# A change to a kernel

A Trainium2 kernel in Tile for eight cores. Each change is traced through the code before it is run; then its result is given, and at the end why.

## The inputs

From the reference program:

~~~python
D_MODEL = 1024
BATCH = 1
SEQ = 2048
DEPTH = 1
CHUNK = 64
N_HEADS_TOTAL = 16
HEAD_DIM = D_MODEL // N_HEADS_TOTAL
N_HEADS_A = 4
LEFT_CHUNKS = 8
BAND = (LEFT_CHUNKS + 1) * CHUNK
MAX_REL = 128
N_HEADS_B = 4
Q_BLOCK = 128
N_HEADS_C = 8
DECAY_LORA = D_MODEL // 16
AAA_LORA = D_MODEL // 16
GATE_LORA = D_MODEL // 8
WIDTH_A = N_HEADS_A * HEAD_DIM
WIDTH_B = N_HEADS_B * HEAD_DIM
WIDTH_C = N_HEADS_C * HEAD_DIM
MIX_WIDTH = WIDTH_A + WIDTH_B + WIDTH_C
COLS_A = 3 * WIDTH_A
COLS_B = 3 * WIDTH_B + N_HEADS_B
COLS_C = 3 * WIDTH_C + DECAY_LORA + AAA_LORA + GATE_LORA
IN_COLS = COLS_A + COLS_B + COLS_C
C_SPLITS = [int(s) for s in np.cumsum([WIDTH_C, WIDTH_C, WIDTH_C, DECAY_LORA, AAA_LORA])]
D_FF = ((8 * D_MODEL // 3 + 127) // 128) * 128
CONV_W = 3
RMS_EPS = 1e-6
LNX_EPS = 64e-5
NEG_INF = -1e30
kernel_name = "hybrid_chunked_fox_rwkv7_convglu"
_drawn_inputs = setup_float32
def setup_float32(seed: int = 0) -> dict:
    key = jax.random.key(0)
    ks = iter(jax.random.split(key, 32))
    nrm = lambda shape, s: jax.random.normal(next(ks), shape, jnp.float32) * s
    L = DEPTH
    return {
        "x": jax.random.normal(next(ks), (BATCH, SEQ, D_MODEL), jnp.float32),
        "mix_norm_g": 1.0 + nrm((L, D_MODEL), 0.02),
        "w_in": nrm((L, D_MODEL, IN_COLS), D_MODEL ** -0.5),
        "q_norm_a": 1.0 + nrm((L, HEAD_DIM), 0.02),
        "k_norm_a": 1.0 + nrm((L, HEAD_DIM), 0.02),
        "rel_bias": nrm((L, N_HEADS_A, 2 * MAX_REL + 1), 0.5),
        "q_norm_b": 1.0 + nrm((L, HEAD_DIM), 0.02),
        "k_norm_b": 1.0 + nrm((L, HEAD_DIM), 0.02),
        "forget_bias": 3.0 + nrm((L, N_HEADS_B), 0.5),
        "shift_mu": jax.random.uniform(next(ks), (L, COLS_C), jnp.float32),
        "w0": -2.0 + nrm((L, WIDTH_C), 0.5),
        "w2": nrm((L, DECAY_LORA, WIDTH_C), 0.5 * DECAY_LORA ** -0.5),
        "a0": nrm((L, WIDTH_C), 0.1),
        "a2": nrm((L, AAA_LORA, WIDTH_C), AAA_LORA ** -0.5),
        "g2": nrm((L, GATE_LORA, WIDTH_C), GATE_LORA ** -0.5),
        "k_k": 0.85 + nrm((L, N_HEADS_C, HEAD_DIM), 0.05),
        "k_a": 1.0 + nrm((L, N_HEADS_C, HEAD_DIM), 0.05),
        "r_k": nrm((L, N_HEADS_C, HEAD_DIM), 0.1),
        "lnx_g": 1.0 + nrm((L, WIDTH_C), 0.02),
        "lnx_b": nrm((L, WIDTH_C), 0.02),
        "w_out": nrm((L, MIX_WIDTH, D_MODEL), MIX_WIDTH ** -0.5),
        "ffn_norm_g": 1.0 + nrm((L, D_MODEL), 0.02),
        "w_up": nrm((L, D_MODEL, 2 * D_FF), D_MODEL ** -0.5),
        "conv_w": nrm((L, CONV_W, D_FF), CONV_W ** -0.5),
        "conv_b": nrm((L, D_FF), 0.02),
        "w_down": nrm((L, D_FF, D_MODEL), D_FF ** -0.5),
    }
def setup_float32(seed=0):
    import zlib
    import numpy as np
    out = dict(_drawn_inputs(seed))
    spreads = {}
    factors = {'mix_norm_g': 3.333,
     'q_norm_a': 8.0,
     'k_norm_a': 8.0,
     'rel_bias': 3.243,
     'q_norm_b': 8.0,
     'k_norm_b': 8.0,
     'w2': 2.832,
     'a0': 3.545,
     'k_k': 7.831,
     'lnx_g': 8.0,
     'lnx_b': 7.6,
     'ffn_norm_g': 3.843,
     'conv_b': 5.876}
    for name, (base, spread) in spreads.items():
        noise = np.random.default_rng([zlib.crc32(name.encode()), seed]).standard_normal(out[name].shape)
        drawn = base * np.exp(spread * noise) if base else spread * noise
        out[name] = __import__('jax').numpy.asarray(drawn.astype(out[name].dtype))
    for name, factor in factors.items():
        out[name] = (out[name] * factor).astype(out[name].dtype)
    return out
def setup_inputs():
    return {k: jnp.asarray(v).astype(jnp.bfloat16) for k, v in setup_float32(0).items()}
~~~

## The kernel

This version passes the check below. Parts that the changes do not touch are left out, as marked.

~~~python
from concourse import mybir
import concourse.bass as bass
from concourse.masks import make_identity
AF = mybir.ActivationFunctionType
OP = mybir.AluOpType
AX = mybir.AxisListType
bf = mybir.dt.bfloat16
f32 = mybir.dt.float32
NEG = -1e30
GROUPS = [list(range(8))]
EIGHT = ("core_a", "core_b", "hbm")
FOUR = ("core_a", "core_b")
# ... lines 13 to 27 left out
def kernel(tc, ins, outs):
# ... lines 29 to 49 left out
    def pst(tag=None, dt=f32):
        if tag is None:
            tag = "rsorsors"[turn[0] % 8]
            turn[0] += 1
        return ps.tile([128, 512 if dt == f32 else 1024], dt, tag=tag, name="pst" + tag, bufs=TAGB[tag])
# ... lines 55 to 66 left out
    kr = at(54592, [128, 1025], bf, "kr")
# ... lines 68 to 70 left out
    rr = at(R2 + 16384, [128, 1025], bf, "rr")
# ... lines 72 to 102 left out
    pool_region = contextlib.ExitStack()
    pool_region.enter_context(tc.manual_schedule(engines={POOL}))
# ... lines 105 to 127 left out
    rows = cst.tile([128, 3, 64], bf, name="rows")
# ... lines 129 to 153 left out
    nc.gpsimd.memset(blk[0:64, 0:64], 1.0)
    nc.gpsimd.memset(blk[64:128, 64:128], 1.0)
    vf = cst.tile([128, 115], f32, name="vf")
    vo = cst.tile([128, 16], f32, name="vo")
    rkv = cst.tile([128, 2], bf, name="rkv")
    nc.vector.memset(rkv[:], 0.0)
    def fold(W, act=False):
        for kt in range(8):
            if act:
                nc.scalar.activation(W[:, kt, :], W[:, kt, :], AF.Copy, scale=vf[:, kt:kt + 1])
            else:
                nc.vector.tensor_scalar(W[:, kt, :], W[:, kt, :], vf[:, kt:kt + 1], None, op0=OP.mult)
    rTs = [cst.tile([128, 4], f32, name=f"rT{i}") for i in range(4)]
    for t_ in (rr, kr):
        nc.vector.memset(t_[:, 0:1], 0.0)
    nc.vector.memset(rinv[:, 0:1], 1.0)
    kA = at(RX, [128, T], bf, "kA")
    kB = at(RX + 4096, [128, T], bf, "kB")
    qA = at(RX + 8192, [128, DC], bf, "qA")
    qB = at(RX + 10240, [128, DC], bf, "qB")
    vAB = at(RX + 12288, [128, 16, 2, 65], bf, "vAB")
    gls = at(RX + 16448, [128, T], bf, "gls")
    yAB = at(RX + 20544, [128, 8, 128], bf, "yAB")
    XO, PO, DO = RX + 22592, RX + 26688, RX + 29760
    vt = at(RX + 30592, [128, 16, 64], bf, "vt")
    rs = at(RX + 32640, [128, 1024], bf, "rs")
    ks = at(RX + 34688, [128, 1024], bf, "ks")
    rk = at(RX + 36736, [128, 1024], bf, "rk")
    was = at(RD + 14336, [128, T], bf, "was")
    fz = cst.tile([128, 16], f32, name="fz")
    xres = cst.tile([128, 8, 258], bf, name="xres")
    def proj(out, W, c0, rhs_of):
        for kt in range(8):
            mm(out, W[:, kt, c0:c0 + 128], rhs_of(kt), start=(kt == 0), stop=(kt == 7))
# ... lines 188 to 199 stand in the diff
    def rinv_of(tb, pp):
        c0 = 512 * tb
        nc.scalar.activation(rinv[:, 1 + c0:513 + c0], pp[:], AF.Ln, scale=1.0 / 1024, bias=epsb[:, 1:2])
        nc.scalar.activation(rinv[:, 1 + c0:513 + c0], rinv[:, 1 + c0:513 + c0], AF.Exp, scale=-0.5)
    def epsm_of(tb, pp):
        nc.vector.tensor_scalar(epsm[:, 512 * tb:512 * tb + 512], pp[:], 1e-6 / 1024, 1e-12, op0=OP.mult, op1=OP.add)
    def rT_of(tb):
        c0 = 512 * tb
        pr = pst("o")
        for j in range(4):
            mm(pr[:, j:j + 1], rinv[0:1, 1 + c0 + 128 * j:129 + c0 + 128 * j], onef[0:1, 0:1], start=(j == 0), stop=(j == 3))
        nc.vector.tensor_copy(rTs[tb][:], pr[:, 0:4])
    def values(tt):
        pv = pst("s")
        for kt in range(8):
            mm(pv[:, 0:193], xT[:, kt, 16 + 128 * tt:144 + 128 * tt], Wv[:, kt, :], start=(kt == 0), stop=(kt == 7))
        sc = rTs[tt // 4][:, tt % 4:tt % 4 + 1]
        nc.scalar.activation(vt[:, tt, :], pv[:, 0:64], AF.Copy, scale=sc)
        nc.scalar.activation(vAB[:, tt, :, 0:64], pv[:, 64:192].rearrange("p (a b) -> p a b", b=64), AF.Copy, scale=sc)
        nc.scalar.activation(fz[:, tt:tt + 1], pv[:, 192:193], AF.Copy, scale=sc)
    def squares(h, dve):
        xq = at(R2, [128, 8, 1024], bf, "xq")
        for kt in range(8):
            xs = xT[:, kt, 16 + 1024 * h:1040 + 1024 * h]
            if kt in dve:
                nc.vector.tensor_tensor(xq[:, kt, :], xs, xs, op=OP.mult)
            else:
                nc.scalar.activation(xq[:, kt, :], xs, AF.Square)
        return xq
    def ss_mm(pp, xq, kt, i):
        mm(pp[:], ones[:], xq[:, kt, 512 * i:512 * i + 512], start=(kt == 0), stop=(kt == 7))
    def rk_mm(pp, kt, tb):
        mm(pp[:], Wrk[:, kt, :], xT[:, kt, 16 + 512 * tb:528 + 512 * tb], start=(kt == 0), stop=(kt == 7))
    def lora_mm():
        pw = [pst("s"), pst("s")]
        for i in range(2):
            proj(pw[i][:, 0:257], Wl, 128 * i, lambda kt: xT[:, kt, bass.ds(pid * 256 + 15, 257)])
        return pw
    def lora(pw):
        ro = rinv[:, bass.ds(pid * 256, 257)]
        for i in range(2):
            nc.vector.tensor_tensor(lown[:, i, :], pw[i][:, 0:257], ro, op=OP.mult)
            nc.vector.tensor_scalar(lsh[:, i, :], lown[:, i, 1:257], vo[:, 7 + i:8 + i], None, op0=OP.mult)
            nc.vector.scalar_tensor_tensor(lsh[:, i, :], lown[:, i, 0:256], vf[:, 15 + i:16 + i], lsh[:, i, :], op0=OP.mult, op1=OP.add)
            if i == 0:
                nc.scalar.activation(lsh[0:64, 0, :], lsh[0:64, 0, :], AF.Tanh)
            else:
                nc.scalar.activation(lsh[:, 1, :], lsh[:, 1, :], AF.Sigmoid)
    def share():
        dst = [t_[:].rearrange("p (r c) -> p r c", r=8) for t_ in (was, gls)]
        with tc.collective(replica_groups=GROUPS, shared_outs=dst, sems=2) as cc:
            n_ = [cc.remote_dma_broadcast_einops(dst[i], lsh[:, i, :], remote_sem=cc.sems[i], repeat="R p c -> S p R c") for i in range(2)]
            for i in range(2):
                cc.wait_inc(cc.sems[i], n_[i], acquire=[dst[i]])
# ... lines 254 to 261 stand in the diff
            mm(pa_[64 * hf:64 * hf + 64, :], w2s[64:128, :], was[64:128, cc0:cc0 + 512])
        nc.scalar.activation(ld[:, 4 * q:4 * q + 4, 1:129], pz[:].rearrange("p (a b) -> p a b", b=128), AF.Sigmoid, bias=vf[:, 10:11])
        nc.scalar.activation(av[:, 4 * q:4 * q + 4, :], pa_[:].rearrange("p (a b) -> p a b", b=128), AF.Sigmoid, bias=vf[:, 11:12])
    def norm_sq(pp):
        sq = at(R2 + 36864, [128, 512], bf, "sq", bufs=2)
        nc.scalar.activation(sq[:], pp[:], AF.Square)
        return sq
    def norm_mm(sq, eps_ap, tag):
        p2 = pst(tag)
        mm(p2[:], blk[:], sq[:], start=True, stop=False)
        if len(eps_ap.shape) == 4:
            eps_ap = eps_ap.rearrange("p i o t -> p i (o t)")
            mm(p2[:].rearrange("p (i t) -> p i t", t=128), blk[:], eps_ap, start=False, stop=True)
        else:
            mm(p2[:], blk[:], eps_ap, start=False, stop=True)
        return p2
    def norm_fa(p2):
        fa = at(R2 + 32768, [128, 512], f32, "fa", bufs=2)
        nc.scalar.activation(fa[:], p2[:], AF.Ln, scale=1.0 / 64)
        nc.scalar.activation(fa[:], fa[:], AF.Exp, scale=-0.5)
        return fa
    def norm_out(pp, fa, gcol, dstA, dstB):
        nc.vector.scalar_tensor_tensor(dstA, pp[0:64, :], vf[0:64, gcol:gcol + 1], fa[0:64, :], op0=OP.mult, op1=OP.mult)
        nc.vector.scalar_tensor_tensor(dstB, pp[64:128, :], vf[64:128, gcol:gcol + 1], fa[64:128, :], op0=OP.mult, op1=OP.mult)
    def k_mm(tb, tag="r"):
        pk = pst(tag)
        proj(pk[:], Wk, 0, lambda kt: xT[:, kt, 16 + 512 * tb:528 + 512 * tb])
        return pk
    def k_eps(tb):
        return epsm[:, 512 * tb:512 * tb + 512]
    def q_eps(j):
        return epsm[:].rearrange("p (i two t) -> p i two t", two=2, t=128)[:, 4 * j:4 * j + 4, bass.ds(par, 1), :]
    def k_out(tb, pk, fa):
        norm_out(pk, fa, 17, kA[0:64, 512 * tb:512 * tb + 512], kB[0:64, 512 * tb:512 * tb + 512])
    def q_mm(j, tag):
        pq = pst(tag)
        own = xT[:, :, 16:16 + T].rearrange("p k (i two t) -> p k i two t", two=2, t=128)
        for kt in range(8):
            mm(pq[:].rearrange("p (i t) -> p i t", t=128), Wq[:, kt, :],
               own[:, kt, 4 * j:4 * j + 4, bass.ds(par, 1), :].rearrange("p i o t -> p i (o t)"), start=(kt == 0), stop=(kt == 7))
        return pq
    def q_out(j, pq, fa):
        norm_out(pq, fa, 18, qA[0:64, 512 * j:512 * j + 512], qB[0:64, 512 * j:512 * j + 512])
# ... lines 305 to 323 left out
    def vmix(q):
        sl = slice(8 * q, 8 * q + 8)
        nc.gpsimd.tensor_tensor(vs1[:, sl, :], vt[:, sl, :], omr[:].unsqueeze(1).to_broadcast([128, 8, 64]), op=OP.mult)
        nc.gpsimd.tensor_tensor(vs2[:, sl, :], vt[:, sl, :], rows[:, 0:1, :].to_broadcast([128, 8, 64]), op=OP.mult)
# ... lines 328 to 345 left out
    def prep_decay(q):
        cs = slice(4 * q, 4 * q + 4)
        nc.vector.tensor_tensor_scan(cl[:, cs].rearrange("p a b -> p (a b)"), m0[:].rearrange("p a b -> p (a b)"),
                                     ld[:, cs].rearrange("p a b -> p (a b)"), 0.0, op0=OP.mult, op1=OP.add)
        nc.vector.tensor_copy(cm[:, cs], cl[:, cs, 64])
        nc.vector.tensor_tensor(cl[:, cs], cl[:, cs], cm[:, cs].unsqueeze(2).to_broadcast([128, 4, 129]), op=OP.subtract)
# ... lines 352 to 355 left out
    def prep_k2(q):
        f = slice(512 * q, 512 * q + 512)
        avf = av[:, 4 * q:4 * q + 4].rearrange("p a b -> p (a b)")
        nc.gpsimd.tensor_scalar(k2[:, f], avf, vf[:, 13:14], vo[:, 5:6], op0=OP.mult, op1=OP.add)
        nc.gpsimd.tensor_tensor(k2[:, f], k2[:, f], ks[:, f], op=OP.mult)
    def prep(q):
        cs = slice(4 * q, 4 * q + 4)
        f = slice(512 * q, 512 * q + 512)
        rn = rns[q]
        avf = av[:, cs].rearrange("p a b -> p (a b)")
        nc.vector.scalar_tensor_tensor(kq[:, f], kq[:, f], float(2.0 ** 10), rn[:], op0=OP.mult, op1=OP.mult)
        nc.vector.tensor_tensor(ksq[:, f], kq[:, f], avf, op=OP.mult)
        nc.vector.tensor_tensor(Bt[:, cs], v4(ksq, q), Pi[:, cs], op=OP.mult)
        nc.vector.tensor_tensor(AR[:, cs, 0, :], v4(kq, q), P[:, cs, 0:128], op=OP.mult)
        nc.vector.tensor_tensor(AR[:, cs, 1, :], v4(rs, q), P[:, cs, 1:129], op=OP.mult)
        nc.vector.tensor_tensor(Kt[:, cs], v4(k2, q), Pi[:, cs], op=OP.mult)
    def prep_late(q):
# ... lines 373 to 377 left out
        nc.gpsimd.tensor_tensor(rk[:, f], rs[:, f], k2[:, f], op=OP.mult)
# ... lines 379 to 387 left out
    ss = [pst("r"), pst("r")]
    prk = [pst("s"), pst("s")]
    for kt in range(8):
        for i in range(2):
            ss_mm(ss[i], xq, kt, i)
        for i in range(2):
            rk_mm(prk[i], kt, i)
    pk = [None] * 4
    rinv_of(0, ss[0])
    epsm_of(0, ss[0])
    rinv_of(1, ss[1])
    epsm_of(1, ss[1])
# ... lines 400 to 407 left out
    pk[0] = k_mm(0)
    evac_rk(0, prk[0])
    rT_of(0)
    pk[1] = k_mm(1)
    evac_rk(1, prk[1])
    rT_of(1)
    fa0 = norm_mm(norm_sq(pk[0]), k_eps(0), "r")
    xq = squares(1, (0, 2, 4, 6, 7))
    values(0)
    values(1)
    fa1 = norm_mm(norm_sq(pk[1]), k_eps(1), "r")
    k_out(0, pk[0], norm_fa(fa0))
    values(2)
    k_out(1, pk[1], norm_fa(fa1))
    values(3)
# ... lines 423 to 431 left out
    gd(out=rows[:, 0, :], in_=mu_d[bass.ds(pid * 64 + 1024, 64)].partition_broadcast(128))
    gd(out=fb[:], in_=ins["forget_bias"][0].partition_broadcast(128))
    gd(out=rows[:, 1, :], in_=ins["lnx_g"][0].partition_broadcast(128))
    gd(out=rows[:, 2, :], in_=ins["lnx_b"][0].partition_broadcast(128))
# ... lines 436 to 456 left out
    identf = cst.tile([128, 128], f32, name="identf")
    make_identity(nc, identf[:])
    level_masks((4, 8, 16))
    flip = cst.tile([128, 128], bf, name="flip")
    nc.gpsimd.memset(flip[:], 0.0)
    nc.gpsimd.affine_select(out=flip[:], in_=flip[:], compare_op=OP.not_equal, fill=1.0, base=-127, pattern=[[1, 128]], channel_multiplier=1)
    cwide = cst.tile([128, 384], bf, name="cwide")
    nc.gpsimd.memset(cwide[:], 0.0)
    nc.gpsimd.affine_select(out=cwide[:], in_=cwide[:], compare_op=OP.is_ge, fill=NEG, base=128, pattern=[[-1, 384]], channel_multiplier=1)
    maskB = cst.tile([128, 256], bf, name="maskB")
    nc.gpsimd.tensor_copy(maskB[:], cwide[:, bass.ds(par * (-128) + 128, 256)])
    nc.gpsimd.tensor_copy(fbf[:], fb[:])
    nc.gpsimd.tensor_scalar(omr[:], rows[:, 0, :], -1.0, 1.0, op0=OP.mult, op1=OP.add)
    nc.gpsimd.tensor_copy(tabr[:, 0:511], tabr[:, 511:512].to_broadcast([1, 511]))
    gd(out=ext[:], in_=tabr[:])
    bandr = cst.tile([128, 640], bf, name="bandr")
    e0 = ext[:]
    nc.gpsimd.dma_start(out=bandr[:], in_=bass.AP(e0.tensor, e0.offset, [[1, 128], [1, 640]]))
    band = cst.tile([128, 640], bf, name="band")
    biasA = cst.tile([128, 768], bf, name="biasA")
    def bias_a():
        nc.gpsimd.memset(biasA[:], NEG)
        for c0, c1 in ((0, 512), (512, 640)):
            pf = pst("s")
            mm(pf[:, 0:c1 - c0], flip[:], bandr[:, c0:c1])
            nc.scalar.activation(band[:, c0:c1], pf[:, 0:c1 - c0], AF.Copy)
        nc.gpsimd.memset(band[0:64, 576:640], NEG)
        nc.gpsimd.memset(band[64:128, 0:64], NEG)
        nc.gpsimd.tensor_copy(biasA[:, bass.ds(par * 128, 640)], band[:])
    fold(Wl)
    fold(Wq)
    ss = [pst("r"), pst("r")]
    for kt in range(8):
        for i in range(2):
# ... lines 491 to 496 stand in the diff
    share()
    prk = [pst("r"), pst("r")]
    for i in range(2):
        for kt in range(8):
            rk_mm(prk[i], kt, 2 + i)
    for i in range(2):
# ... lines 503 to 539 stand in the diff
    Kt2 = at(RD + 24704, [128, 8, 128], bf, "Kt2")
    def scales():
        nc.vector.tensor_tensor(Dl[:, 0:7], cl[:, 0:7, 128], cm[:, 1:8], op=OP.add)
        nc.vector.memset(Dl[:, 7:8], 0.0)
        cmx = cst.tile([64, 1], f32, name="cmx")
        nc.vector.tensor_copy(cmx[:], cm[64:128, 0:1])
        nc.vector.tensor_tensor(Dl[0:64, 7:8], cl[0:64, 7, 128:129], cmx[:], op=OP.add)
    def scales_exp():
        nc.scalar.activation(Dl[:], Dl[:], AF.Exp, scale=E5)
    def scales_copy():
        nc.vector.tensor_copy(D[:, 0:8], Dl[0:64, :])
        nc.vector.tensor_copy(D[:, 8:16], Dl[64:128, :])
    Atok = at(RD + 12416, [128, 16, 2, 64], bf, "Atok")
    Bneg = at(RD + 16512, [128, 16, 64], bf, "Bneg")
    Ktok = at(RD + 18560, [128, 16, 64], bf, "Ktok")
    Hh = at(RD + 20608, [64, 16, 64], bf, "Hh")
    Rh = at(RD + 22656, [64, 16, 128], bf, "Rh")
    LM = at(R2, [128, 16, 4, 128], bf, "LM")
    TT = at(R2 + 16384, [128, 16, 128], bf, "TT")
    TN = at(R2 + 20480, [128, 16, 128], bf, "TN")
    AU = at(R2 + 24576, [128, 16, 2, 64], bf, "AU")
    Gt = at(R2 + 41088, [64, 16, 64], bf, "Gt")
    Na = at(R2 + 43136, [64, 8, 64], bf, "Na")
    dD = at(RX + 30592, [64, 16, 64], bf, "dD")
    Gc = at(RX + 32640, [64, 8, 64], bf, "Gc")
    Hc = at(RX + 33664, [64, 8, 64], bf, "Hc")
    b4 = lambda m_: m_[:].unsqueeze(1).to_broadcast([128, 4, 128])
    p4 = lambda p_: p_[:].rearrange("p (a b) -> p a b", b=128)
    qof = lambda grp: (grp % 2, grp // 2)
    def tok(q, k_):
        src, dst, sgn = ((lambda c_: AR[:, c_, 0, :], Atok[:, :, 0, :], 1.0), (lambda c_: Bt2[:, c_, :], Bneg[:], -1.0),
                         (lambda c_: Kt2[:, c_, :], Ktok[:], 1.0))[k_]
        pb = pst("r", bf)
        for i in range(4):
            nc.tensor.transpose(pb[:, 128 * i:128 * i + 128], src(4 * q + i), ident[:])
        pv4 = pb[:, 0:512].rearrange("p (c h k) -> p h c k", h=2, k=64)
        for hf in range(2):
            nc.scalar.activation(dst[:, 8 * hf + 4 * q:8 * hf + 4 * q + 4], pv4[:, hf], AF.Copy, scale=sgn)
    def lm_mm(grp):
        cs = [4 * grp + i for i in range(4)]
        sl = slice(4 * grp, 4 * grp + 4)
        for j in cs:
            hs = slice(64 * (j // 8), 64 * (j // 8) + 64)
            c_ = j % 8
            pl = pst("r")
            ar = AR[hs, c_, :, :].rearrange("p a b -> p (a b)")
            mm(pl[:, 0:256], Bt[hs, c_, :], ar)
            mm(pl[:, 256:512], Kt[hs, c_, :], ar)
            lmj = LM[:, j].rearrange("p a b -> p (a b)")
            if j % 2 == 0:
                nc.vector.tensor_tensor(lmj, pl[:], lmask[:].rearrange("p a b -> p (a b)"), op=OP.mult)
            else:
                nc.scalar.activation(lmj[:, 0:256], pl[:, 0:256], AF.Copy, scale=-1.0)
                nc.scalar.activation(lmj[:, 256:512], pl[:, 256:512], AF.Copy)
                l4 = lmj.rearrange("p (a b t) -> p a b t", b=2, t=128)
                nc.gpsimd.affine_select(out=l4, in_=l4, compare_op=OP.is_ge, fill=0.0, base=-1, pattern=[[0, 2], [1, 2], [1, 128]], channel_multiplier=-1)
    def lm_fin(grp):
        cs = [4 * grp + i for i in range(4)]
        sl = slice(4 * grp, 4 * grp + 4)
        sel = nc.gpsimd.affine_select(out=LM[:, sl, 0, :], in_=LM[:, sl, 0, :], compare_op=OP.not_equal, fill=1.0, base=0, pattern=[[0, 4], [1, 128]],
                                channel_multiplier=-1)
        nc.vector.tensor_tensor(TT[:, sl], LM[:, sl, 0, :], b4(m2T), op=OP.mult)
        pb = pst("r", bf)
        for i, j in enumerate(cs):
            nc.tensor.transpose(pb[:, 128 * i:128 * i + 128], TT[:, j, :], ident[:])
        nc.scalar.activation(TN[:, sl].rearrange("p a b -> p (a b)"), pb[:, 0:512], AF.Copy)
        return sel
# ... lines 607 to 636 left out
    def fin1(grp):
        cs = [4 * grp + i for i in range(4)]
        sl = slice(4 * grp, 4 * grp + 4)
        pa_ = pst("r")
        for i, j in enumerate(cs):
            mm(pa_[:, 128 * i:128 * i + 128], TT[:, j, :], Atok[:, j].rearrange("p a b -> p (a b)"))
        nc.scalar.activation(AU[:, sl].rearrange("p a b c -> p a (b c)"), p4(pa_), AF.Copy)
    def fin2(grp):
        cs = [4 * grp + i for i in range(4)]
        sl = slice(4 * grp, 4 * grp + 4)
        pg = pst("r")
        for i, j in enumerate(cs):
            mm(pg[0:64, 64 * i:64 * i + 64], AU[:, j, 0, :], Bneg[:, j, :])
        for i, j in enumerate(cs):
            mm(pg[0:64, 256 + 64 * i:320 + 64 * i], Bneg[:, j, :], AU[:, j, 1, :], start=True, stop=False)
            mm(pg[0:64, 256 + 64 * i:320 + 64 * i], Ktok[:, j, :], Vc[:, j, :], start=False, stop=True)
        pN = pst("r")
        for p in range(2):
            j = cs[2 * p]
            mm(pN[0:64, 64 * p:64 * p + 64], Bneg[:, j, :], AU[:, j, 0, :])
        f_ = lambda t_: t_.rearrange("p a b -> p (a b)")
        nc.vector.tensor_tensor(f_(Gt[:, sl]), pg[0:64, 0:256], f_(dD[:, sl]), op=OP.add)
        nc.scalar.activation(f_(Hh[:, sl]), pg[0:64, 256:512], AF.Copy)
        nc.vector.tensor_tensor(Na[:, 2 * grp:2 * grp + 2], pN[0:64, 0:128].rearrange("p (a b) -> p a b", b=64),
                                dD[:, sl].rearrange("p (a two) b -> p a two b", two=2)[:, :, 0, :], op=OP.add)
    def pair(grp):
        pc = pst("r")
        for p in range(2):
            j = 4 * grp + 2 * p
            mm(pc[0:64, 64 * p:64 * p + 64], Na[:, 2 * grp + p, :], Gt[:, j + 1, :])
        for p in range(2):
            j = 4 * grp + 2 * p
            mm(pc[0:64, 128 + 64 * p:192 + 64 * p], Gt[:, j + 1, :], Hh[:, j, :])
        nc.scalar.activation(Gc[:, 2 * grp:2 * grp + 2].rearrange("p a b -> p (a b)"), pc[0:64, 0:128], AF.Copy)
        nc.vector.tensor_tensor(Hc[:, 2 * grp:2 * grp + 2], pc[0:64, 128:256].rearrange("p (a b) -> p a b", b=64),
                                Hh[:, 4 * grp:4 * grp + 4].rearrange("p (a two) b -> p a two b", two=2)[:, :, 1, :], op=OP.add)
# ... lines 673 to 705 left out
    def forget_d():
        for i in range(3):
            ch = cst.tile([16, 128], bf, name=f"ch{i}")
            nc.vector.tensor_copy(ch[:], cr[:])
            if i < 2:
                nc.vector.tensor_tensor(cr[:], cr[:], ch[:], op=OP.subtract)
            last_row = nc.gpsimd.dma_start(out=kB[65 + i:66 + i, :].rearrange("o (a b) -> o a b", b=128), in_=ch[:])
        return last_row
# ... lines 714 to 724 left out
    r16 = lambda i_: rows[:, i_:i_ + 1, :].to_broadcast([128, 16, 64])
# ... lines 726 to 740 left out
    def out_norm(q):
        qs = slice(8 * q, 8 * q + 8)
        y_ = pys[q][:].rearrange("p (a b) -> p a b", b=64)
        nc.scalar.activation(ysq[:, qs, :], y_, AF.Square)
        nc.vector.reduce_sum(s2[:, qs], ysq[:, qs, :], axis=AX.X)
        nc.scalar.activation(s2[:, qs], s2[:, qs], AF.Ln, scale=1.0 / 64, bias=epsb[:, 0:1])
        nc.scalar.activation(s2[:, qs], s2[:, qs], AF.Exp, scale=-0.5)
    def out_gate(q):
        qs = slice(8 * q, 8 * q + 8)
        y_ = pys[q][:].rearrange("p (a b) -> p a b", b=64)
        b_ = yb[:, qs, :]
        nc.vector.tensor_tensor(b_, y_, s2[:, qs].unsqueeze(2).to_broadcast([128, 8, 64]), op=OP.mult)
        nc.vector.tensor_tensor(b_, b_, GG[:, qs, :], op=OP.mult)
        nc.vector.tensor_tensor(ypad[:, qs, bass.ds(par * 64, 64)], b_, BB[:, qs, :], op=OP.add)
    def out_send(q):
        pb = pst("r", bf)
        for i in range(8):
            nc.tensor.transpose(pb[:, 128 * i:128 * i + 128], ypad[:, 8 * q + i, :], ident[:])
        nc.scalar.activation(sendC[:, 4 * q:4 * q + 4, 2:258], pb[:].rearrange("p (a b) -> p a b", b=256), AF.Copy)
    odd = lambda t_, q: t_[:, 8 * q:8 * q + 8, :].rearrange("p (a two) b -> p a two b", two=2)
    pys = [None, None]
    def inner(q):
        pys[q] = pst("r")
        for i in range(8):
            j = 8 * q + i
            o = pys[q][:, 64 * i:64 * i + 64]
            mm(o, LM[:, j, 1, :], AU[:, j, 1, :], start=(i == 0), stop=False)
            mm(o, LM[:, j, 3, :], Vc[:, j, :], start=False, stop=False)
    def state(m):
        pS = pst("r")
        mm(pS[0:64, 0:64], Gc[:, m, :], Sp[:, 2 * m, :])
        nc.vector.tensor_tensor(Sp[:, 2 * m + 2, :], pS[0:64, 0:64], Hc[:, m, :], op=OP.add)
    def outer(q):
        pO = pst("r")
        for i in range(4):
            mm(pO[0:64, 64 * i:64 * i + 64], Gt[:, 8 * q + 2 * i, :], Sp[:, 8 * q + 2 * i, :])
        nc.vector.tensor_tensor(odd(Sp, q)[:, :, 1, :], pO[0:64, 0:256].rearrange("p (a b) -> p a b", b=64), odd(Hh, q)[:, :, 0, :], op=OP.add)
    def finish(q):
        for i in range(8):
            j = 8 * q + i
# ... lines 781 to 787 stand in the diff
            if k_ + 1 < len(steps):
                Xn = level_x(*steps[k_ + 1])
            level_u(n, g_, Xk, k_ % 2 == 1)
            yield
            if 8 <= k_ < 14:
                tok((k_ - 8) // 3, (k_ - 8) % 3)
            if k_ in (14, 15):
                gate_mm(k_ - 14)
            if k_ == 16:
                bonus()
            if 17 <= k_ < 21:
# ... lines 799 to 814 stand in the diff
        pair(3)
        state(1)
        fin3(1)
        yield
        state(2)
        inner(0)
        yield
        state(3)
        outer(0)
        yield
        fin3(2)
        state(4)
        yield
        finish(0)
        state(5)
        yield
        out_norm(0)
        fin3(3)
        yield
        state(6)
        yield
        out_gate(0)
        inner(1)
        yield
        outer(1)
        yield
        finish(1)
        yield
        out_norm(1)
        out_send(0)
        yield
        yield
        out_gate(1)
        yield
        yield
        out_send(1)
        nc.vector.tensor_copy(sendC[:, 1:8, 0:2], sendC[:, 0:7, 256:258])
        with tc.collective(replica_groups=GROUPS, shared_outs=[recvC[:]], sems=1) as cc:
            (rv,) = cc.sems
            n_ = cc.remote_dma_broadcast_einops(recvC[:], sendC[:], remote_sem=rv, rearrange="R p S c -> S p R c")
            cc.wait_inc(rv, n_, acquire=[recvC[:]])
        yield
    seq = (4, 8, 16, 32, 64, 128)
    def rn_exp(q):
# ... lines 859 to 911 stand in the diff
        mx = at(DO, [128, 4], f32, "mx", bufs=4)
        mb = at(DO + 128, [128, 1], bf, "mb", bufs=4)
        for b_ in range(nbank):
            bl = blocks[4 * b_:4 * b_ + 4]
            w_ = 128 * len(bl)
            pS = pst("s")
            ms = [x_ for x_ in range(len(bl)) if 4 * b_ + x_ >= m_from]
            mm(pS[:, 0:w_], q_t[:, 128 * i:128 * i + 128], k_t[:, 128 * bl[0]:128 * bl[0] + w_], start=True, stop=not ms)
            if ms:
                mo = (4 * b_ + ms[0] - m_from) * 128
                mm(pS[:, 128 * ms[0]:w_], ident[:], m_ap[:, mo:mo + w_ - 128 * ms[0]], start=False, stop=True)
            nc.vector.reduce_max(mb[:] if nbank == 1 else mx[:, b_:b_ + 1], pS[:, 0:w_], axis=AX.X)
            if b_ == nbank - 1 and nbank > 1:
                nc.vector.reduce_max(mb[:], mx[:, 0:nbank], axis=AX.X)
            yield mb
    def max_row(i, q_t, mb):
        po = pst("o")
        mm(po[0:1, 128:256], mb[:], ident[:])
        nc.vector.tensor_copy(q_t[64:65, 128 * i:128 * i + 128], po[0:1, 128:256])
        return po
    def pass2(po, i, q_t, k_t, v_t, blocks, m_ap, m_from, ycol):
        nb = len(blocks)
        nbank = (nb + 3) // 4
        held = None
        def weigh(b_, bl, pT):
            for x_, kb in enumerate(bl):
                mm(po[:, 0:65], pT[:, 128 * x_:128 * x_ + 128], vAB[:, kb, v_t, :], start=(b_ == 0 and x_ == 0),
                   stop=(b_ == nbank - 1 and x_ == len(bl) - 1))
        for b_ in range(nbank):
            bl = blocks[4 * b_:4 * b_ + 4]
            w_ = 128 * len(bl)
            pS = pst("s")
            for x_, kb in enumerate(bl):
                o = pS[:, 128 * x_:128 * x_ + 128]
                g_ = 4 * b_ + x_
                mm(o, k_t[:, 128 * kb:128 * kb + 128], q_t[:, 128 * i:128 * i + 128], start=True, stop=g_ < m_from)
                if g_ >= m_from:
                    mm(o, m_ap[:, 128 * (g_ - m_from):128 * (g_ - m_from) + 128], ident[:], start=False, stop=True)
            pT = at(PO, [128, 512], bf, "pT", bufs=3)
            nc.scalar.activation(pT[:, 0:w_], pS[:, 0:w_], AF.Exp)
            if held:
                weigh(*held)
            held = (b_, bl, pT)
            yield
        weigh(*held)
        rc = at(DO + 320, [128, 1], f32, "rc", bufs=2)
        nc.vector.reciprocal(rc[:], po[:, 64:65])
        nc.vector.tensor_scalar(yAB[:, i, ycol:ycol + 64], po[:, 0:64], rc[:, 0:1], None, op0=OP.mult)
        yield
    jobs = []
    for i in range(8):
        ab = list(range(max(0, 2 * i - 4), 2 * i + 2))
        mA = biasA[:, 128 * (6 - len(ab)):768]
        jobs.append(((i, qA, kA, ab, mA, 0), (i, qA, kA, 0, ab, mA, 0, 0)))
# ... lines 966 to 972 stand in the diff
            a_ = pass1(*jobs[t_][0]) if t_ < 16 else iter(())
            c_ = pass2(pos[t_ - 2], *jobs[t_ - 2][1]) if t_ >= 2 else iter(())
            first = True
            go_a = go_c = True
            while go_a or go_c:
                r_ = next(a_, None)
                go_a = r_ is not None
                if go_a:
                    mbs[t_] = r_
                if first and 1 <= t_ < 17:
                    j_ = jobs[t_ - 1][0]
                    pos[t_ - 1] = max_row(j_[0], j_[1], mbs[t_ - 1])
                first = False
                go_c = next(c_, 0) is None
                yield
    wu = []
    wo = at(RO, [128, 8, 1024], bf, "wo")
    wud = ins["w_up"][0].rearrange("(k p) (g c) -> p k g c", p=128, g=2)
    def late_loads(rows_in):
        wod = ins["w_out"][0]
        wl = []
        wl.append(nc.sync.dma_start(out=wo[0:64, 0:4, :], in_=wod[0:256, :].rearrange("(h p) c -> p h c", p=64)))
        wl.append(nc.sync.dma_start(out=wo[64:128, 0:4, :], in_=wod[256:512, :].rearrange("(h p) c -> p h c", p=64)))
        wl.append(nc.sync.dma_start(out=wo[:, 4:8, :], in_=wod[512:1024, :].rearrange("(h p) c -> p h c", p=128)))
        wu.append(at(R1, [128, 8, 2, 1408], bf, "wu0"))
        for s_ in range(2):
            for g_ in range(2):
                wl.append(nc.sync.dma_start(out=wu[0][:, :, g_, 704 * s_:704 * s_ + 704], in_=wud[:, :, g_, 704 * s_:704 * s_ + 704]))
        tc.add_manual_dep(wl[0].ins, rows_in.ins.name, mybir.DependencyInfo(mybir.DependencyClass.Sync, mybir.DependencyReason.DATA), reason="small loads first")
        for a_, b_ in zip(wl[1:], wl[:-1]):
            tc.add_manual_dep(a_.ins, b_.ins.name, NOSYNC, reason="load order")
        nc.gpsimd.memset(ypad[:], 0.0)
        nc.gpsimd.memset(sendC[:, 0, 0:2], 0.0)
        nc.gpsimd.memset(sendAB[:, 0, 0:2], 0.0)
# ... lines 1007 to 1039 stand in the diff
            nc.gpsimd.tensor_copy(xres[:], xT[:, :, bass.ds(pid * 256 + 14, 258)])
            late_loads(hold["rows"])
    g1, g2 = steps, attend()
    for k_ in range(80):
        next(g1, None)
        if k_ % 2:
            side(k_ // 2)
        if k_ >= 6:
            next(g2, None)
    for g_ in (g1, g2):
        for _ in g_:
            pass
    pb = pst("s", bf)
    for i in range(8):
        nc.tensor.transpose(pb[:, 128 * i:128 * i + 128], yAB[:, i, :], ident[:])
    nc.vector.tensor_copy(sendAB[:, :, 2:130], pb[:].rearrange("p (a b) -> p a b", b=128))
    nc.vector.tensor_copy(sendAB[:, 1:8, 0:2], sendAB[:, 0:7, 128:130])
    region.close()
    il.close()
    act = at(RX, [128, NF, 256], bf, "act")
    x1 = at(RX + 11264, [128, 8, 258], f32, "x1")
    x1b = at(RX + 19520, [128, 8, 258], bf, "x1b")
    x1q = at(RX + 23648, [128, 8, 258], bf, "x1q")
    h2 = at(RX + 27776, [128, 8, 258], bf, "h2")
    r2 = at(RX + 31904, [128, 258], f32, "r2")
    mAB = at(RX + 32960, [128, 4, 258], bf, "mAB")
    mC = at(RX + 35040, [128, 4, 258], bf, "mC")
    rC = recvC[:].rearrange("p (h two) c -> p h two c", two=2)
    nc.vector.tensor_tensor(mC[:], rC[:, :, 0, :], rC[:, :, 1, :], op=OP.add)
    with tc.collective(replica_groups=GROUPS, shared_outs=[recvAB[:]], sems=1) as cc:
        (rv,) = cc.sems
        n_ = cc.remote_dma_broadcast_einops(recvAB[:], sendAB[:], remote_sem=rv, rearrange="R p S c -> S p R c")
        cc.wait_inc(rv, n_, acquire=[recvAB[:]])
    rAB = recvAB[:].rearrange("p (h two) c -> p h two c", two=2)
# ... lines 1074 to 1076 left out
    wu.append(at(R2, [128, 8, 2, 1408], bf, "wu1"))
    prev = None
    dmas = []
    for s_ in range(2):
        for g_ in range(2):
            dmas.append(nc.sync.dma_start(out=wu[1][:, :, g_, 704 * s_:704 * s_ + 704],
                                          in_=wud[:, :, g_, 1408 + 704 * s_:1408 + 704 * s_ + 704]))
    wd = at(RD, [128, NF, 1024], bf, "wd")
    wdd = ins["w_down"][0].rearrange("(k p) c -> p k c", p=128)
    for s_ in range(2):
        dmas.append(nc.sync.dma_start(out=wd[:, 11 * s_:11 * s_ + 11, :], in_=wdd[:, 11 * s_:11 * s_ + 11, :]))
    for a_, b_ in zip(dmas[1:], dmas[:-1]):
        tc.add_manual_dep(a_.ins, b_.ins.name, NOSYNC, reason="load order")
# ... lines 1090 to 1129 left out
    for tt in range(2):
        for ch in range(2):
            po = pst()
            for c_ in range(4):
                cc_ = 4 * ch + c_
                mm(po[:, 128 * c_:128 * c_ + 128], x1b[:, cc_, 2 + 128 * tt:130 + 128 * tt], ident[:], start=(c_ == 0), stop=False)
            for f_ in range(NF):
                mm(po[:], act[:, f_, 128 * tt:128 * tt + 128], wd[:, f_, 512 * ch:512 * ch + 512], start=False, stop=(f_ == NF - 1))
# ... lines 1138 to 1144 left out
            nc.sync.dma_start(out=ov[:, tt, :, 512 * ch:512 * ch + 512], in_=every[:])
    est.close()
~~~

## The check

Each version is built for the chip and then run in the instruction-level simulator with its race detector on. The run must end, and the outputs must be finite and agree with the reference within bounds. A version can fail by a data race, a semaphore race, a deadlock, NaN or inf, wrong values, a read of memory that it has not written, or a refusal by the build. The simulator fills memory that was never written with NaN and refuses most reads of bytes that still belong to an earlier tile. Tile gives a tile its slot at its first write; tiles of one tag take their slots in the order in which the code first writes them, while other ready work may be reordered; a deadlock over slots is found when the kernel is built.

## Change 1, to the kernel above

~~~diff
--- before.py
+++ after.py
@@ -188,12 +188,14 @@
     def shift(dst, src, mcol, n0, n1):
         nc.vector.tensor_scalar(dst[:, n0:n1], src[:, 1 + n0:1 + n1], vo[:, mcol - 8:mcol - 7], None, op0=OP.mult)
         nc.vector.scalar_tensor_tensor(dst[:, n0:n1], src[:, n0:n1], vf[:, mcol:mcol + 1], dst[:, n0:n1], op0=OP.mult, op1=OP.add)
-    def evac_rk(tb, prk):
+    def evac_rk(tb, prk, what=None):
         c0 = 512 * tb
         rb = rinv[:, 1 + c0:513 + c0]
         hf, o = tb // 2, (tb % 2) * 512
-        nc.vector.tensor_tensor(kr[64 * hf:64 * hf + 64, 1 + o:513 + o], prk[64:128, :], rb[64:128, :], op=OP.mult)
-        nc.vector.tensor_tensor(rr[64 * hf:64 * hf + 64, 1 + o:513 + o], prk[0:64, :], rb[0:64, :], op=OP.mult)
+        if what in (None, 0):
+            nc.vector.tensor_tensor(kr[64 * hf:64 * hf + 64, 1 + o:513 + o], prk[64:128, :], rb[64:128, :], op=OP.mult)
+        if what in (None, 1):
+            nc.vector.tensor_tensor(rr[64 * hf:64 * hf + 64, 1 + o:513 + o], prk[0:64, :], rb[0:64, :], op=OP.mult)
         if tb == 1:
             nc.vector.tensor_copy(kr[64:128, 0:1], kr[0:64, 1024:1025])
             nc.vector.tensor_copy(rr[64:128, 0:1], rr[0:64, 1024:1025])
@@ -254,8 +256,8 @@
     ld = at(RD + 18432, [128, 8, 129], f32, "ld")
     av = at(RD + 22560, [128, 8, 128], bf, "av")
     def gates(q):
-        pz = pst("r")
-        pa_ = pst("r")
+        pz = pst("r" if q == 0 else "s")
+        pa_ = pst("s")
         for hf in range(2):
             cc0 = 1024 * hf + 512 * q
             mm(pz[64 * hf:64 * hf + 64, :], w2s[0:64, :], was[0:64, cc0:cc0 + 512])
@@ -491,6 +493,8 @@
             ss_mm(ss[i], xq, kt, i)
     rinv_of(2, ss[0])
     rinv_of(3, ss[1])
+    epsm_of(2, ss[0])
+    epsm_of(3, ss[1])
     nc.scalar.preload_act_table_set("sigmoid_and_others")
     pw = lora_mm()
     lora(pw)
@@ -503,37 +507,31 @@
         c0 = 1024 + 512 * i
         for j in range(4):
             nc.sync.dma_start(out=rTs[2 + i][:, j:j + 1], in_=rinv[0:1, 1 + c0 + 128 * j:129 + c0 + 128 * j].unsqueeze(2))
-    for i in range(2):
-        evac_rk(2 + i, prk[i])
-    for i in range(2):
-        epsm_of(2 + i, ss[i])
-    for tt in range(4, 7):
-        values(tt)
-    bias_a()
-    pk[2] = k_mm(2, "o")
-    for q in range(2):
+    def keys(q):
         f = slice(512 * q, 512 * q + 512)
         shift(ks, kr, 9, 512 * q, 512 * q + 512)
         nc.vector.tensor_scalar(kq[:, f], ks[:, f], vf[:, 12:13], None, op0=OP.mult)
         nc.vector.tensor_tensor(ksq[:, f], kq[:, f], kq[:, f], op=OP.mult)
-    values(7)
-    sq2 = norm_sq(pk[2])
-    pk[3] = k_mm(3, "o")
-    sq3 = norm_sq(pk[3])
-    vmix(0)
-    gates(0)
-    gates(1)
     rns = []
-    for q in range(2):
+    def norm_k(q):
         pn = pst("r")
         mm(pn[:], blk[:], ksq[:, 512 * q:512 * q + 512])
         rn = at(R2 + 20480, [128, 512], f32, "rn", bufs=2)
         nc.vector.tensor_scalar(rn[:], pn[:], 1e-24, float(2.0 ** 20), op0=OP.max, op1=OP.mult)
         rns.append(rn)
+    evac_rk(2, prk[0], 0)
+    gates(0)
+    gates(1)
     back = nc.scalar.preload_act_table_set("natural_log_exp_and_others")
+    keys(0)
     prep_k2(0)
-    prep_k2(1)
-    pool_region.close()
+    evac_rk(3, prk[1], 0)
+    evac_rk(2, prk[0], 1)
+    pk[2] = k_mm(2, "o")
+    norm_k(0)
+    evac_rk(3, prk[1], 1)
+    prep_decay(0)
+    pk[3] = k_mm(3, "o")
     Dl = cst.tile([128, 8], f32, name="Dl")
     D = cst.tile([64, 16], f32, name="D")
     Bt2 = at(RD + 22656, [128, 8, 128], bf, "Bt2")
@@ -781,7 +779,11 @@
             mm(pys[q][:, 64 * i:64 * i + 64], Rh[:, j, :], Sp[:, j, :], start=False, stop=(i == 7))
     def recurrence():
         order = (0, 2, 1, 3)
-        steps = [(n, g_) for n in seq for g_ in (order if n < 128 else (0, 1, 2, 3))]
+        steps = [(4, 0), (4, 2)]
+        for a_, b_ in zip(seq[1:], seq[:-1]):
+            steps += [(a_, 0), (b_, 1), (a_, 2), (b_, 3)]
+        steps += [(128, 1), (128, 3)]
+        done = []
         Xn = level_x(*steps[0])
         for k_, (n, g_) in enumerate(steps):
             Xk = Xn
@@ -799,16 +801,17 @@
                 mv(order[k_ - 17])
             if n == 128:
                 fin1(g_)
-                if g_ > 0:
+                done.append(g_)
+                if len(done) > 1:
                     yield
-                    fin2(g_ - 1)
+                    fin2(done[-2])
                     yield
-                if g_ > 1:
-                    pair(g_ - 2)
+                if len(done) > 2:
+                    pair(done[-3])
             yield
         fin2(3)
         yield
-        pair(2)
+        pair(1)
         state(0)
         fin3(0)
         yield
@@ -859,53 +862,60 @@
         nc.scalar.activation(rns[q][:], rns[q][:], AF.Ln)
         nc.scalar.activation(rns[q][:], rns[q][:], AF.Exp, scale=-0.5)
         decay_exp(q)
-    prep_decay(0)
+    rn_exp(0)
     shift(rs, rr, 8, 0, 512)
+    keys(1)
+    values(4)
+    values(5)
+    prep_k2(1)
+    norm_k(1)
+    prep(0)
+    bias_a()
+    values(6)
+    values(7)
+    vmix(0)
+    pool_region.close()
+    lm_mm(0)
+    prep_decay(1)
+    rn_exp(1)
+    sq2 = norm_sq(pk[2])
+    shift(rs, rr, 8, 512, 1024)
+    lm_mm(2)
+    sq3 = norm_sq(pk[3])
+    prep(1)
+    lm_fin(0)
     pq0 = q_mm(0, "s")
-    rn_exp(0)
-    prep(0)
+    p2 = norm_mm(sq2, k_eps(2), "r")
+    fk2 = norm_fa(p2)
+    lm_fin(2)
     values(8)
-    values(9)
-    prep_decay(1)
-    lm_mm(0)
-    shift(rs, rr, 8, 512, 1024)
-    rn_exp(1)
+    p3 = norm_mm(sq3, k_eps(3), "r")
+    k_out(2, pk[2], fk2)
     sq0 = norm_sq(pq0)
-    lm_mm(2)
-    values(10)
-    p2 = norm_mm(sq2, k_eps(2), "r")
-    lm_fin(0)
-    prep(1)
-    fk2 = norm_fa(p2)
-    p2 = norm_mm(sq0, q_eps(0), "s")
-    values(11)
-    lm_fin(2)
-    fa0 = norm_fa(p2)
-    k_out(2, pk[2], fk2)
     lm_mm(1)
-    p3 = norm_mm(sq3, k_eps(3), "r")
-    values(12)
-    q_out(0, pq0, fa0)
     steps = recurrence()
     def step():
         next(steps)
         next(steps)
     step()
+    fk3 = norm_fa(p3)
+    values(9)
+    p2 = norm_mm(sq0, q_eps(0), "s")
     lm_mm(3)
-    fk3 = norm_fa(p3)
-    values(13)
-    pq1 = q_mm(1, "s")
+    k_out(3, pk[3], fk3)
+    step()
+    fa0 = norm_fa(p2)
     lm_fin(1)
-    values(14)
+    values(10)
+    pq1 = q_mm(1, "o")
+    q_out(0, pq0, fa0)
     step()
+    values(11)
+    values(12)
+    last = lm_fin(3)
     sq1 = norm_sq(pq1)
-    k_out(3, pk[3], fk3)
-    values(15)
-    last = lm_fin(3)
-    step()
     il = contextlib.ExitStack()
     il.enter_context(tc.issue_after(last.ins))
-    vmix(1)
     def pass1(i, q_t, k_t, blocks, m_ap, m_from):
         nb = len(blocks)
         nbank = (nb + 3) // 4
@@ -966,7 +976,7 @@
         ib = 7 - i
         bb = list(range(2 * ib + 2))
         jobs.append(((ib, qB, kB, bb, maskB, 2 * ib), (ib, qB, kB, 1, bb, maskB, 2 * ib, 64)))
-    jobs = [jobs[0], jobs[2]] + [jobs[x_] for y_ in range(6) for x_ in (2 * y_ + 1, 2 * y_ + 4)] + [jobs[13], jobs[15]]
+    jobs = [jobs[x_] for x_ in (0, 2, 4, 6, 1, 8, 3, 10, 5, 12, 7, 14, 9, 11, 13, 15)]
     def attend():
         mbs, pos = {}, {}
         for t_ in range(18):
@@ -1007,33 +1017,38 @@
     hold = {}
     def side(i_):
         if i_ == 0:
+            for tt in range(13, 16):
+                values(tt)
+            hold["p2"] = norm_mm(sq1, q_eps(1), "s")
+        elif i_ == 1:
             forget_a()
             scales()
-            hold["p2"] = norm_mm(sq1, q_eps(1), "s")
-        elif i_ == 1:
+            hold["fa"] = norm_fa(hold["p2"])
+            vmix(1)
+        elif i_ == 2:
             forget_ln()
             scales_exp()
-            hold["fa"] = norm_fa(hold["p2"])
-        elif i_ == 2:
+            q_out(1, pq1, hold["fa"])
+        elif i_ == 3:
             forget_add()
             scales_copy()
-            q_out(1, pq1, hold["fa"])
             prep_late(0)
             prep_late(1)
             level_masks((32, 64, 128))
             nc.gpsimd.tensor_tensor(dD[:], ident[0:64, 0:64].unsqueeze(1).to_broadcast([64, 16, 64]),
                                     D[:].unsqueeze(2).to_broadcast([64, 16, 64]), op=OP.mult)
-        elif i_ == 3:
+        elif i_ == 4:
             forget_b()
             vshift(0)
-        elif i_ == 4:
+        elif i_ == 5:
             forget_c()
             vshift(1)
-        elif i_ == 5:
+        elif i_ == 6:
+            hold["rows"] = forget_d()
+        elif i_ == 7:
             vmean(0)
-            hold["rows"] = forget_d()
-        elif i_ == 6:
             vmean(1)
+        elif i_ == 8:
             pgv = pst("s", bf)
             nc.tensor.transpose(pgv[:, 0:96], vrows2[:], ident[0:96, 0:96])
             nc.vector.tensor_copy(vf[:, 19:115], pgv[:, 0:96])
~~~

### Trace

1. Hunks in order.
 - `evac_rk` gains `what`: 0 writes the `kr` half, 1 the `rr` half, None both.
 - `gates`: `pz` takes tag "r" for q=0 and "s" for q=1; `pa_` takes "s".
 - `epsm_of(2/3)` moves up to just after `rinv_of(2/3)`.
 - The block after `share()`: `keys` and `norm_k` become functions, `pk[2]`, `pk[3]` move from "o" to "r", `prep_decay(0)` moves up, and `values(4..7)`, `bias_a`, `vmix(0)` and `pool_region.close()` move down.
 - `recurrence`: `steps` is skewed, and `done` drives `fin2` and `pair`.
 - The body before `pass1` is reordered; `pq1` takes "o"; `vmix(1)` leaves it.
 - `jobs` gets a new permutation.
 - `side` runs nine stages instead of seven.

2. `evac_rk` halves. Calls with tb 0 and 1 pass no `what`, so both halves and the column-0 copies still run. For tb=2, hf=1 and o=0, so `kr[64:128, 1:513]` is written. For tb=3, columns 513:1025 are. `keys(0)` reads `kr[:, 1:513]` and `kr[:, 0:512]`; columns 1:513 come from tb 0 and 2, and column 0 from the memset and the tb==1 copy. `keys(1)` reads 512:1025, after `evac_rk(3, prk[1], 0)`. `shift(rs, rr, 8, 0, 512)` follows `evac_rk(2, prk[0], 1)`, and the 512:1024 half follows `evac_rk(3, prk[1], 1)`. All four halves run once, so every byte has a writer. Closed.

3. `epsm_of(2, ss[0])` has VectorE read a bank that ScalarE reads in `rinv_of`. The Trainium skill's PSUM page makes read against read in one bank and quadrant a collision. The accesses are to one tracked tile, and Tile serialises two engines on a same-bank pair. The move also frees `ss` before `prk` needs the slots.

4. Is there a slot cycle on "r"? The turn string "rsorsors" has three r, three s and two o, which fits eight banks; `TAGB` itself is left out. Order on "r" from here: ss0, ss1, prk0, prk1, pz(0), pk2, pn0, pk3, pn1, then `lm_mm`.
 - prk1 reuses ss0's slot, whose readers are already written.
 - pz(0) takes ss1's slot, and the sigmoid frees it.
 - pk2 needs prk0 or pz(0) gone; `evac_rk(2, prk[0], 1)` stands before it.
 - pn0 fits beside prk1 and pk2.
 - pk3 comes after pn0's `tensor_scalar` and prk1's last half.
 - pn1 is then the third beside pk2 and pk3.

5. pk2 and pk3 now stay live until `k_out(2)` and `k_out(3)`, which leaves one circulating slot. Eight `pl` tiles each end with VectorE or ScalarE copies into `LM`. `lm_fin(0)`'s `pb` ends with the copy to `TN`. `p2` ends at `fk2 = norm_fa(p2)`, placed before `lm_fin(2)`. Then comes `pb`, then `p3`, then `k_out(2)` frees pk2. During `lm_mm(1)` and the first `step()`, pk3 and p3 are held and one slot remains. Does anything needed to free them wait for a later "r" tile? `norm_fa(p3)` needs only p3 and an `fa` slot; `k_out(3)` needs pk3 and that result. Neither takes data from the recurrence, and the single slot cycles as long as each level evacuates its own tile. The bodies of `level_x` and `level_u` are left out, so this remains a small residue. No cycle in the printed lines.

6. Tag "s": `gates` places three tiles after two `pw`. The two `pw` end in `lora`, before `share`, which `gates` needs anyway; each gate tile ends in a sigmoid. `pq0` is held to `q_out(0)`, with the `values` tiles and `p2` circulating in two others. Tag "o": pq1 follows the two `pr` tiles and frees in `side(2)` at k=5; the first `max_row` comes at t=1, k=8. Closed.

7. Overlaid SBUF. `rn` (two of 2048 bytes at R2+20480) shares bytes with `TN`; `lm_fin(0)` now follows `prep(1)`, the last reader of `rn`. `rr` shares with `TT`, and its last `shift` also precedes `lm_fin(0)`. `vt` and `dD` share RX+30592: `vmix(1)` is in `side(1)` and `dD` is written in `side(3)`. `av` and `Bt2` overlap at RD+22656: `prep(1)` precedes `prep_late` in `side(3)`. `sq` has two slots, and `sq0` is now requested after both `norm_mm(sq2)` and `norm_mm(sq3)`. The addresses of `cl`, `P`, `Pi`, `vs1` are left out; `prep_decay(0)` now precedes `keys(1)`, and no printed line sets those buffers against `kr`.

8. The manual Pool order. New order: `prep_k2(0)`, `prep_k2(1)`, the `biasA`/`band` operations, `vmix(0)`. `prep_k2(1)` needs `ks[:, 512:1024]` from `keys(1)`, whose inputs need none of these Pool operations. `band` needs only PE and ScalarE. `vmix(0)` reads `vt` 0..7, after `values(7)`. No loop. `issue_after(last.ins)` touches only Pool operations traced later.

9. The recurrence. `steps` is (4,0),(4,2),(8,0),(4,1),(8,2),(4,3),(16,0),(8,1)… ending (128,0),(64,1),(128,2),(64,3),(128,1),(128,3): 2+20+2 = 24 as before. `level_x(steps[k_+1])` runs before `level_u` of step k_. Same-group successors sit four apart in the middle, 3 apart for (4,2)→(8,2) and (64,1)→(128,1), and 2 apart for (4,0)→(8,0) and (64,3)→(128,3). At distance 2 the `level_u` ran one trip earlier. Closed.

10. First trips: step call 1 touches groups 0 and 2, finished by `lm_fin(0)` and `lm_fin(2)`. Call 2 does `level_x(8,0)`. Call 3 does `level_x(4,1)`, and `lm_fin(1)` stands just before it. `level_x(4,3)` waits for trip 4, after `lm_fin(3)`. Masks for 32 are first used at index 10, in trip 9, the 19th `next`; six are spent, so k=12. `level_masks((32, 64, 128))` runs in `side(3)`, k=7. `tok` begins on the 18th `next`, k=11, after `prep_late` at k=7. Closed.

11. The tail: `mv` runs in trips 17..20 for groups 0,2,1,3. `fin1` goes 0 (trip 18), 2 (20), 1 (22), 3 (23). `fin2(0)` runs in trip 20, `fin2(2)` and `pair(0)` in 22, `fin2(1)` and `pair(2)` in 23, then `fin2(3)`, `pair(1)`, `state(0)`, `pair(3)`, `state(1)`. Every `pair` follows its `fin2`; `state(2)` and `state(3)` follow `pair(1)`.

12. `side` and `jobs`. `values` 4..15 each occur once, 13..15 in `side(0)`, so `fz` is whole before `forget_a` in `side(1)`. Attention starts at k=6: t=0 takes two trips, t=1 two, t=2 and t=3 three each (two-bank A jobs), so t=4, the first B job with `qB` block 7, starts at k=16. `forget_d`, which fills `kB` rows 65..67, is in `side(6)`, k=13. `q_out(1)` is at k=5. The sixteen job indices are all distinct. `late_loads` in `side(8)`, k=17, finds `hold["rows"]`; its `ypad` memset precedes `out_gate(0)`, which comes after all 24 trips.

13. No fault is found. The riskiest new access is the long hold of pk2 and pk3 on "r"; `fk2 = norm_fa(p2)` before `lm_fin(2)`, and `k_out(2, pk[2], fk2)` straight after p3, keep a slot free. The remaining doubt is a slot or overlay cycle in left-out lines, so a build deadlock would be the first alternative. The forecast is a pass.

Verdict before the run: it passes the check (chance of passing: 77 in 100).

### Result

The version passed the check.

## Why change 1 passed

A near version read memory that it had not written, or went out of bounds:

~~~text
concourse.bass_interp.WorkerFailure: Worker process crashed during simulation: 1 (exit code 1), 2 (exit code 1), 3 (exit code 1), 4 (exit code 1), 5 (exit code 1), 6 (exit code 1), 7 (exit code 1), 8 (exit code 1)
Worker 1 raised RuntimeError: Attempt to read data for sbuf tensor ks_225 (id: 49) accessed memory that's uninitialized
(The other workers' errors are in this exception's `raised`, and on stderr.)
~~~

From that version to this one:

~~~diff
--- before.py
+++ after.py
@@ -524,6 +524,6 @@
     gates(1)
     back = nc.scalar.preload_act_table_set("natural_log_exp_and_others")
+    keys(0)
     prep_k2(0)
-    keys(0)
     evac_rk(3, prk[1], 0)
     evac_rk(2, prk[0], 1)
~~~

One place where the change can break is the order of `keys(0)` and `prep_k2(0)`. In `prep_k2(0)`, GpSimd runs `nc.gpsimd.tensor_tensor(k2[:, f], k2[:, f], ks[:, f], op=OP.mult)`. The bytes `ks[:, 0:512]` are written only by the `shift(ks, kr, 9, ...)` inside `keys(0)`, which the change turned from straight-line code into a function that must be called first.

Tile orders an access after writes already traced. A read traced ahead of its only writer has no write to wait for; the later `shift` becomes a write after the read.

The near version differs only in having `prep_k2(0)` before `keys(0)`. Its message names `ks_225` as "memory that's uninitialized", which ties directly to that swapped line. With `keys(0)` first, the multiply depends on the VectorE write. The second half holds the same way: `keys(1)` stands before `prep_k2(1)`, and `evac_rk(3, prk[1], 0)` before `keys(1)`.

The rule comes from the message and the check's text; the dependence tracking is Tile's. The pass itself shows that no slot cycle was found in the build and that the run met no race, but does not settle the chip.

The trace in hindsight. The forecast was right. Step 2 came closest to deciding it: it found writers for `kr` before `keys`, and step 8 tied `prep_k2(1)` to `keys(1)`. Neither stated that `keys(0)` precedes `prep_k2(0)`, the line the near version breaks. Step 13 instead ranked "the long hold of pk2 and pk3" as riskiest.

Step 1 is false where it says that `pk[2]` and `pk[3]` move from "o" to "r": the diff removes and adds them with the same tag, `pk[2] = k_mm(2, "o")` and `pk[3] = k_mm(3, "o")`. The error runs on. Pk2 and pk3 do not belong in step 4's order on "r". Step 5's single circulating "r" slot does not arise from them. In step 6, pq1 on "o" directly follows pk2 and pk3, and it finds a slot because `k_out(2, pk[2], fk2)` and `k_out(3, pk[3], fk3)` stand before `pq1 = q_mm(1, "o")`. Step 13's long hold is on "o", not on "r". The distances in step 9 recount correctly.

Steps 4, 5 and 7 rested partly on left-out lines (`TAGB`, `level_x`, `level_u`, overlay addresses). The pass settles the slot-cycle doubt at build.

To carry over. When straight-line code becomes a function called among reordered Tile work, check for each reader, half by half, that the call writing its operand is traced before it.
